# A change to a kernel

A Trainium2 kernel in raw Bass. Each change is traced through the code before it is run; then its result is given, and at the end why.

## The inputs

From the reference program:

~~~python
D_MODEL = 1024
BATCH = 1
SEQ = 512
DEPTH = 1
DEC_BATCH = 8
DEC_SEQ = 4
PAST_LEN = 4096
PAGE_SIZE = 128
MIX_DIM = D_MODEL
CONV_DIM = MIX_DIM // 2
CONV_HEADS = 8
CONV_WIDTH = 3
SSM_DIM = MIX_DIM - CONV_DIM
SSM_GROUP = 16
SSM_GROUPS = SSM_DIM // SSM_GROUP
SSM_STATE = 64
IN_DIM = 3 * CONV_DIM + SSM_DIM
N_EXPERT_GROUPS = 4
EXPERTS_PER_GROUP = 8
N_EXPERTS = N_EXPERT_GROUPS * EXPERTS_PER_GROUP
TOP_K = 2
D_EXPERT = D_MODEL // 4
N_MOD = 6
EPS = 1e-6
DT_MIN = 1e-3
DT_MAX = 1e-1
kernel_name = 'hymba_conv_s5_hmoe_adaln_step'
~~~

The reference program's inputs, by name, type and shape:

~~~text
x_prompt: float32 [1, 512, 1024]
x_sample: float32 [8, 4, 1024]
state_conv: float32 [1, 8, 2, 512]
state_ssm_re: float32 [1, 8, 32, 64]
state_ssm_im: float32 [1, 8, 32, 64]
c_prompt: float32 [1, 1024]
c_sample: float32 [8, 1024]
w_ada: float32 [1, 1024, 6144]
b_ada: float32 [1, 6144]
norm1_g: float32 [1, 1024]
norm2_g: float32 [1, 1024]
w_in: float32 [1, 1024, 2048]
conv_w: float32 [1, 3, 512]
lambda_re: float32 [1, 32, 64]
lambda_im: float32 [1, 32, 64]
log_dt: float32 [1, 32]
ssm_b_re: float32 [1, 32, 64, 16]
ssm_b_im: float32 [1, 32, 64, 16]
ssm_c_re: float32 [1, 32, 16, 64]
ssm_c_im: float32 [1, 32, 16, 64]
ssm_d: float32 [1, 512]
w_glu: float32 [1, 512, 512]
b_glu: float32 [1, 512]
out_norm_conv_g: float32 [1, 512]
out_norm_ssm_g: float32 [1, 512]
w_out: float32 [1, 1024, 1024]
w_router_group: float32 [1, 1024, 4]
b_router_group: float32 [1, 4]
w_router_expert: float32 [1, 4, 1024, 8]
b_router_expert: float32 [1, 4, 8]
w_expert_gate: float32 [1, 32, 1024, 256]
w_expert_up: float32 [1, 32, 1024, 256]
w_expert_down: float32 [1, 32, 256, 1024]
final_norm_g: float32 [1024]
~~~

## The kernel

This version passes the check below. Parts that the changes do not touch are left out, as marked.

~~~python
from contextlib import ExitStack
import math
# ... lines 3 to 8 stand in the diff
ACT = mybir.ActivationFunctionType
AX_X = mybir.AxisListType.X
P = 128
D = 1024
KT = D // P
NP_TOK, NB, NS = 512, 8, 4
NS_TOK = NB * NS
TOK = NP_TOK + NS_TOK
TILES = [(0, 128), (128, 128), (256, 128), (384, 128), (512, 32)]
ROWS = 1 + NB
FT = 4
# ... lines 20 to 23 left out
GR, GH, ST = 32, 16, 64
NJ = GR // 2
# ... lines 26 to 38 stand in the diff
STREAM = ([("ada", c) for c in range(4)] + [("in", c) for c in range(4)]
          + [("ada", c) for c in range(4, 12)] + [("glu", 0), ("out", 0), ("out", 1)])
BLOCK_OF = {name: n for n, name in enumerate(STREAM)}
def bank_jobs():
# ... lines 43 to 57 left out
    jobs += [("YT", (f, h), "v") for f in range(FT) for h in range(2)]
# ... lines 59 to 68 left out
JOB_OF = {(name, key): n for n, (name, key, _) in enumerate(JOBS)}
def emptied(n):
    owner = JOBS[n][2]
    return owner, sum(o == owner for _, _, o in JOBS[:n + 1])
def build(nc, t):
    ctx = ExitStack()
# ... lines 75 to 80 stand in the diff
            n = 1
            for s in shape:
                n *= s
            words = n if dt != BF16 else (n + 1) // 2
            v = arena[0:rows, KB(k):KB(k) + words]
            if dt != F32:
                v = v.bitcast(dt)
            if len(shape) == 1:
                return v
# ... lines 90 to 103 stand in the diff
        rot_w = [at(56, NJ, NC), at(60, NJ, NC)]
        g2_row = at(48, D, rows=ROWS)
        mod_out = at(52, 2, 512, rows=ROWS)
# ... lines 107 to 113 stand in the diff
        x_tok = at(96, 5, D)
        g_sb = at(96, GR, CH * GH, rows=GH)
        y_conv = at(96, FT, TOK)
        cv_p = at(105, FT, 2 + NP_TOK)
        cv_s = at(113.125, FT, NB, 2 + NS)
        h2T = [at(105, KT, P), at(109, KT, P)]
        hT = at(116, KT, TOK)
        gates = at(116, 4, D)
        WT = [at(133, NJ, P), at(141, NJ, P)]
        gates_s = at(133, 4, D, rows=NS_TOK)
        CA = [at(149, NJ, CH + 1, GH), at(158, NJ, CH + 1, GH)]
        u_ph = at(167, FT, CH, UC)
        x1 = at(149, 5, D)
        fg = at(169, D)
        par = at(177, 2560)
        u_pk = at(177, GR, UC)
        sg = at(177, FT, TOK)
        mod_row = at(187, 2 * D, rows=ROWS)
        E = [at(187, NJ, NC), at(191, NJ, NC)]
        yT = at(187, FT, TOK)
        h2 = [at(187, D), at(191, D)]
# ... lines 135 to 139 left out
        S = [at(195, NJ, UC), at(200, NJ, UC)]
        sq = at(195.5, FT, TOK)
        sqc = at(105, FT, TOK)
        ident = at(205, P)
# ... lines 144 to 158 left out
        cnt = small[:, 425:430]
# ... lines 160 to 176 left out
        dt_, x_, k_, r_, mag, ang, sin_a, sin_h, cos_a, den, am1, fr, fi = (par_at(NJ) for _ in range(13))
        bits_ = par_at(NJ).bitcast(I32)
        ph = [[par_at(NJ) for i in range(2)] for r in range(2)]
        assert off[0] <= 2560
        wr = at(114.5, KT, NG + NE)
# ... lines 182 to 191 left out
        posm = at(98, 5, NE)
        tri = at(98.75, P, dt=BF16)
        ones_b = at(99, P, dt=BF16)
        iota = at(99.25, P)
        vtok = at(99.75, 5, NE, 2, dt=BF16)
        vt = at(100.5, 5, 4)
        w32 = at(101, NE)
        w4 = at(101.25, NG)
# ... lines 200 to 214 stand in the diff
        junk = at(32, D)
# ... lines 216 to 219 left out
        bank_full = sem("bank_full")
# ... lines 221 to 237 left out
        mix_a, x1_ready = sem("mix_a"), sem("x1_ready")
        ss_x1, rstd1_ready, h2_ready = sem("ss_x1"), sem("rstd1_ready"), sem("h2_ready")
# ... lines 240 to 254 stand in the diff
        acc_ready, ss_x2, rstd2_ready = sem("acc_ready"), sem("ss_x2"), sem("rstd2_ready")
        y_ready, y_out = sem("y_ready"), [sem("y_out0"), sem("y_out1")]
        mod_d = nc.dram_tensor("mod_rows", [ROWS, 4, D], F32, kind="Internal").ap()
        h2_d = nc.dram_tensor("h2_rows", [TOK, D], F32, kind="Internal").ap()
        y_d = nc.dram_tensor("expert_rows", [2 * TOK, D], F32, kind="Internal").ap()
        def job(name, key=0):
            return JOB_OF[(name, key)]
        def bank(n):
            return banks[n % 8]
        def wait_full(eng, n):
            eng.wait_ge(bank_full, n + 1)
        def wait_emptied(eng, n):
            owner, count = emptied(n)
            eng.wait_ge(bank_free[owner], count)
        def block_value(n):
            return 16 * (n // NBUF + 1)
        def last_job_of(n):
            kind, c = STREAM[n]
            if kind == "ada":
                return job("ada", c)
# ... lines 275 to 283 stand in the diff
            for i, (t0, n) in enumerate(TILES):
                src = t["x_prompt"][t0:t0 + n, :] if i < 4 else t["x_sample"]
                sp.dma_start(x_tok[0:n, i, :], src).then_inc(x_in[i], 16)
            for n, (kind, c) in enumerate(STREAM):
                b = n % NBUF
                if kind == "ada" and c >= 4:
                    if c >= 4 + NBUF:
                        wait_emptied(sp, job("ada", c - NBUF))
                    sp.dma_start(ada_bias[:, c % NBUF, :], t["b_ada"][:, 512 * c:512 * c + 512]).then_inc(bias_in[c % NBUF], 16)
                if n >= NBUF:
                    wait_full(sp, last_job_of(n - NBUF))
# ... lines 295 to 324 stand in the diff
                dst = t["y_prompt"][t0:t0 + n, :] if i < 4 else t["y_sample"]
                sp.dma_start(dst, x2[i % 2][0:n, :]).then_inc(y_out[i % 2], 16)
            sp.wait_ge(pass_open, passes + 1)
            for i, (t0, n) in enumerate(TILES):
                if i >= 2:
                    sp.wait_ge(acc_ready, i - 1)
                sp.dma_start(y01[i % 2][0:n], y_d[2 * t0:2 * (t0 + n), :].rearrange("(t k) d -> t k d", k=2)).then_inc(y_in[i % 2], 16)
# ... lines 332 to 335 left out
            sp.wait_ge(y_out[0], 16 * 3)
            sp.wait_ge(y_out[1], 16 * 2)
        @block.gpsimd
        def _(pool):
# ... lines 340 to 365 left out
            pool.sem_inc(w_ready, 1)
# ... lines 367 to 397 left out
            for i, (t0, n) in enumerate(TILES):
                src = t["x_prompt"][t0:t0 + n, :] if i < 4 else t["x_sample"]
                pool.dma_start(x1[0:n, i, :], src).then_inc(x_again, 16)
# ... lines 401 to 405 left out
            for i, (t0, n) in enumerate(TILES):
                pool.wait_ge(ss_x1, i + 1)
                power(rstd[0:n, i:i + 1], ms[0:n, i:i + 1], ms[0:n, i:i + 1], D, rstd1_ready)
                pool.wait_ge(h2_ready, i + 1)
                pool.dma_start(h2_d[t0:t0 + n, :], h2[i % 2][0:n, :]).then_inc(h2_stored[i % 2], 16)
            pool.wait_ge(x1_ready, 10)
            link(pool.memset(tri, 1.0))
            link(pool.affine_select(out=tri, in_=tri, compare_op=ALU.is_gt, fill=0.0, base=0,
                                    pattern=[[1, P]], channel_multiplier=-1))
            link(pool.memset(ones_b, 1.0))
            for out, pattern, base, mult in ((iota, [[1, P]], 0, 0), (w32, [[-1, NE]], NE, 0),
                                             (w4, [[-1, NG]], NG, 0), (tok_id, [[P, 5]], 0, 1)):
                link(pool.iota(out, pattern=pattern, base=base, channel_multiplier=mult,
                               allow_small_or_imprecise_dtypes=True))
            pool.sem_inc(moe_consts, 1)
            wait_full(pool, job("rl", 4))
            for b in range(2):
                link(pool.memset(xg[b], 0.0))
            pool.wait_ge(h2_stored[0], 16 * 3)
# ... lines 425 to 457 stand in the diff
            pool.wait_ge(state_out, 16 * 4)
        @block.scalar
        def _(act):
# ... lines 461 to 469 left out
            for dst, src in loads:
                act.dma_start(dst, src).then_inc(par_in, 16)
# ... lines 472 to 474 left out
            for i, (t0, n) in enumerate(TILES):
# ... lines 476 to 500 left out
            src = bank(n)[:, 0:FT * NS_TOK].rearrange("p (f b s) -> p f s b", f=FT, b=NB)
# ... lines 502 to 566 left out
            for i in range(6):
                if i < 5:
                    rows = TILES[i][1]
                    for h in range(2):
                        n = job("mc", (i, h))
                        wait_full(act, n)
                        if i > 0:
                            act.wait_ge(x1_ready, 2 * i - 1 + h)
                        ins = nc.scalar.activation(mix_t[h][0:rows, :], bank(n)[0:rows, :], ACT.Copy,
                                                   scale=rstd_m[0:rows, i:i + 1])
                        done(ins)
                    act.wait_ge(x1_ready, 2 * i + 2)
# ... lines 579 to 582 left out
                if i > 0:
# ... lines 584 to 586 left out
                    for h in range(2):
                        n = job("hT", (i - 1, h))
                        wait_full(act, n)
                        done(nc.scalar.activation(h2T[(i - 1) % 2][:, 4 * h:4 * h + 4, 0:rows],
                                                  bank(n)[:, :].rearrange("p (k n) -> p k n", k=4)[:, :, 0:rows], ACT.Copy))
            act.wait_ge(lg_ready, 1)
            nc.scalar.activation(ex, ex, ACT.Exp).then_inc(ex_ready, 1)
            act.wait_ge(d_ready, 1)
# ... lines 595 to 631 stand in the diff
                    act.wait_ge(ss_x2, i)
                nc.scalar.activation(junk[0:n, :], x1[0:n, i, :], ACT.Square, accum_out=ms[0:n, i:i + 1]).then_inc(ss_x2, 1)
        @block.vector
        def _(dve):
# ... lines 636 to 648 left out
            def ts(out, a, s1, op0, s2=None, op1=None):
                if op1 is None:
                    link(V.tensor_scalar(out, a, s1, None, op0))
                else:
                    link(V.tensor_scalar(out, a, s1, s2, op0, op1))
            def stt(out, a, s, b, op0, op1):
                link(V.scalar_tensor_tensor(out=out, in0=a, scalar=s, in1=b, op0=op0, op1=op1))
# ... lines 656 to 719 left out
            def ada_rows(c):
# ... lines 721 to 738 left out
                dve.sem_inc(mod_row_ready, 1)
            dve.sem_inc(bbar_ready, 1)
# ... lines 741 to 744 left out
            dve.sem_inc(w_ready, 1)
# ... lines 746 to 770 left out
            dve.sem_inc(hs_ready, 1)
# ... lines 772 to 774 left out
            dve.sem_inc(ca_ready, 1)
# ... lines 776 to 793 left out
            dve.sem_inc(setup_done, 1)
# ... lines 795 to 816 left out
            dve.sem_inc(scan_done, 1)
# ... lines 818 to 834 left out
            dve.sem_inc(cv_ready, 1)
# ... lines 836 to 849 left out
            dve.sem_inc(conv_done, 1)
# ... lines 851 to 856 left out
            dve.sem_inc(states_ready, 1)
            for f in range(FT):
# ... lines 859 to 870 left out
                dve.sem_inc(yT_ready, 1)
# ... lines 872 to 876 left out
            dve.sem_inc(ysm_ready, 1)
# ... lines 878 to 880 left out
            dve.sem_inc(ymix_ready, 1)
# ... lines 882 to 887 left out
            dve.sem_inc(msm_ready, 1)
# ... lines 889 to 893 left out
            for i in range(6):
                if i < 5:
                    rows = TILES[i][1]
                    gt = gates if i < 4 else gates_s
                    for h in range(2):
# ... lines 899 to 906 left out
                        V.tensor_tensor(x1[0:rows, i, cols], x1[0:rows, i, cols], m, ALU.add).then_inc(x1_ready, 1)
# ... lines 908 to 922 left out
            col = lambda c: gm[:, :, c:c + 1]
# ... lines 924 to 926 left out
            V.tensor_tensor(ex, lg, wide(0, NG), ALU.subtract).then_inc(lg_ready, 1)
# ... lines 928 to 941 left out
            V.tensor_tensor(wk[:, :, 0:1], col(4), col(2), ALU.subtract).then_inc(d_ready, 1)
# ... lines 943 to 947 left out
            link(V.tensor_reduce(col(6), ex, AX_X, ALU.add))
            dve.wait_ge(dex_ready, 1)
            ts(col(7), wk[:, :, 0:1], 1.0, ALU.add)
            tt(col(6), col(6), col(7), ALU.mult)
            link(V.reciprocal(col(6), col(6)))
            tt(wk[:, :, 1:2], wk[:, :, 0:1], col(6), ALU.mult)
            link(V.tensor_copy(wk[:, :, 0:1], col(6)))
            link(V.tensor_scalar(vti[:, :, 0], tok_id, 2, None, ALU.arith_shift_right))
            link(V.tensor_scalar(vti[:, :, 1], tok_id, 3, None, ALU.bitwise_and))
            ts(vt[:, :, 1], vti[:, :, 1], 2.0, ALU.mult, 1.0, ALU.add)
            link(V.tensor_copy(vt[:, :, 0], vti[:, :, 0]))
            link(V.tensor_copy(vtok[:, :, :, 0], vt[:, :, 0:1].to_broadcast([P, 5, NE])))
            tt(vtok[:, :, :, 1], m2, vt[:, :, 1:2].to_broadcast([P, 5, NE]), ALU.add)
            n = job("pos")
            wait_full(dve, n)
            link(V.tensor_reduce(cnt[:, 0:1], bank(n)[:, 5 * NE:6 * NE], AX_X, ALU.max))
# ... lines 964 to 1033 stand in the diff
                gt = (gates if i < 4 else gates_s)[0:rows, 3, :]
                dve.wait_ge(y_in[i % 2], 16 * (i // 2 + 1))
                a_ = acc[i % 2][0:rows, :]
                ts(a_, y01[i % 2][0:rows, 0, :], wk[0:rows, i, 0:1], ALU.mult)
                stt(a_, y01[i % 2][0:rows, 1, :], wk[0:rows, i, 1:2], a_, ALU.mult, ALU.add)
# ... lines 1039 to 1053 left out
        def _(pe):
            mm = nc.tensor.matmul
# ... lines 1056 to 1208 left out
            for i in range(6):
# ... lines 1210 to 1218 left out
                if i > 0:
                    rows = TILES[i - 1][1]
                    pe.wait_ge(h2_ready, i)
                    for h in range(2):
                        n, bk = open_job("hT", (i - 1, h))
                        for k in range(4):
                            kk = 4 * h + k
                            ins = nc.tensor.transpose(bk[:, P * k:P * k + rows], h2[(i - 1) % 2][0:rows, P * kk:P * (kk + 1)],
                                                      ident[0:rows, 0:rows])
# ... lines 1228 to 1231 left out
                    for k in range(KT):
                        ins = mm(bk[0:rows, 0:NG + NE], h2T[(i - 1) % 2][:, k, 0:rows], wr[:, k, :],
                                 start=(k == 0), stop=(k == KT - 1))
# ... lines 1235 to 1237 left out
            for i in range(6):
                out = bk[:, NE * i:NE * (i + 1)]
                for j in range(min(i, 4) + 1):
                    own = j == i
                    ins = mm(out, tri if own else ones_b, mask_b[:, j, :], start=(j == 0), stop=(j == min(i, 4)))
            fill(n, ins)
            wait_emptied(pe, job("pos"))
# ... lines 1245 to 1311 stand in the diff
    import numpy as np
# ... lines 1313 to 1324 left out
    w_in = x["w_in"][0].reshape(D, 4, 512)[:, [3, 1, 2, 0], :].reshape(D, 4 * 512)
    c = np.concatenate([x["c_prompt"], x["c_sample"]], 0)
    gate_up = np.concatenate([x["w_expert_gate"][0], x["w_expert_up"][0]], 2)
    gate_up = gate_up.reshape(NE, KT, P, 2 * DE).transpose(0, 2, 1, 3).reshape(NE, P, KT * 2 * DE)
    down = x["w_expert_down"][0].reshape(NE, 2, P, D).transpose(0, 2, 1, 3).reshape(NE, P, 2 * D)
    router = np.concatenate([x["w_router_group"][0], x["w_router_expert"][0].transpose(1, 0, 2).reshape(D, NE)], 1)
    b_router = np.concatenate([x["b_router_group"][0], x["b_router_expert"][0].reshape(NE)])
    vectors = [x["ssm_d"][0], x["b_glu"][0], x["out_norm_conv_g"][0], x["out_norm_ssm_g"][0], *x["conv_w"][0]]
    arrays = {
        "x_prompt": x["x_prompt"][0], "x_sample": x["x_sample"].reshape(NS_TOK, D),
# ... lines 1335 to 1371 left out
~~~

## The check

Each version is built for the chip and then run in the instruction-level simulator with its race detector on. The run must end, and the outputs must be finite and agree with the reference within bounds. A version can fail by a data race, a semaphore race, a deadlock, NaN or inf, wrong values, a read of memory that it has not written, or a refusal by the build. The simulator fills memory that was never written with NaN and refuses most reads of bytes that still belong to an earlier tile.

## Change 1, to the kernel above

~~~diff
--- before.py
+++ after.py
@@ -3,6 +3,7 @@
 import concourse.bass as bass
 from concourse import mybir
 F32 = mybir.dt.float32
+F32R = mybir.dt.float32r
 BF16 = mybir.dt.bfloat16
 I32 = mybir.dt.int32
 ALU = mybir.AluOpType
@@ -26,13 +27,17 @@
 NG, NE_G = 4, 8
 NE = NG * NE_G
 DE = 256
-RANKS = TOK // P + 1
+CAP = 64
+RANKS = -(-TOK // CAP)
 EPS = 1e-6
 BIG = 1.0e30
 CHUNK = KT * 512
 EXPERT = KT * 2 * DE + 2 * D
 NBUF = 3
-NSLOT = 4
+NSLOT = 3
+BODY = 6
+HEAD = 4
+SPAN = (NE - HEAD) // BODY
 OOB = 4096.0
 def KB(k):
     return int(256 * k)
@@ -75,6 +80,7 @@
     with ctx:
         def sem(name):
             return ctx.enter_context(nc.semaphore(name))
+        arena_start = -(-nc.sbuf_base // 32) * 32
         arena = ctx.enter_context(nc.sbuf_tensor("arena", [P, KB(207.5)], F32))
         banks = [ctx.enter_context(nc.psum_tensor(f"bank{b}", [P, 512], F32)) for b in range(8)]
         def at(k, *shape, rows=P, dt=F32):
@@ -90,14 +96,20 @@
             names = "abcd"[:len(shape)]
             return v.rearrange(f"p ({' '.join(names)}) -> p {' '.join(names)}",
                                **{names[i]: shape[i] for i in range(1, len(shape))})
+        def rounded(name, k, words):
+            return nc.alloc_sbuf_tensor_at(name, [P, words], F32R, offset=arena_start + 4 * KB(k))[:, :]
         def bc3(v, shape):
             for _ in range(len(shape) - v.ndim):
                 v = v.unsqueeze(v.ndim)
             return v.to_broadcast(shape)
         block_buf = [at(16 * b, KT, 512) for b in range(NBUF)]
-        slot = [at(24 * s, EXPERT) for s in range(NSLOT)]
-        slot_in = [s[:, 0:KT * 512].rearrange("p (k n) -> p k n", k=KT) for s in slot]
-        slot_down = [s[:, KT * 512:EXPERT].rearrange("p (k n) -> p k n", k=2) for s in slot]
+        SLOT_AT = (72, 48, 24)
+        slot = [at(k, EXPERT) for k in SLOT_AT]
+        PARTS = [(0, 4 * 512), (4 * 512, 8 * 512), (8 * 512, 8 * 512 + D), (8 * 512 + D, EXPERT)]
+        raw = [[s[:, a:b] for a, b in PARTS] for s in slot]
+        lo = [[rounded(f"lo{s}_{n}", SLOT_AT[s] + a / 256, b - a) for n, (a, b) in enumerate(PARTS)] for s in range(NSLOT)]
+        hi = [[rounded(f"hi{h}_{n}", k, b - a) for n, (k, (a, b)) in enumerate(zip(ks, PARTS))]
+              for h, ks in enumerate(((0, 8, 16, 20), (116, 133, 124, 141)))]
         w_p = [at(48, NJ, CH, GH), at(56, NJ, CH, GH)]
         u_cm = at(48, GR, CH, GH, rows=UC)
         rot_a, rot_b = at(48, NJ, NC), at(52, NJ, NC)
@@ -107,7 +119,7 @@
         y_cm = at(48, CH, GR, GH, rows=YC)
         g1_row = at(64, D, rows=ROWS)
         X = [at(64, NJ, NB + 1 + NC), at(68.6875, NJ, NB + 1 + NC)]
-        mix_t = [at(64, 512), at(66, 512)]
+        mix_t = [at(32, 512), at(34, 512)]
         ada_bias = at(73.5, NBUF, 512, rows=ROWS)
         first_bias = at(121, 4 * 512, rows=ROWS)
         T = at(80, GR, CH * GH)
@@ -200,15 +212,16 @@
         wk = at(101.5, 5, 2)
         vti = at(101.75, 5, 2, dt=I32)
         tok_id = at(101.875, 5, dt=I32)
-        onehot = [at(102, 5, P, dt=BF16), at(103.25, 5, P, dt=BF16)]
-        idx = at(104.5, 4, 2, dt=I32)
-        idxf = at(104.75, 4)
-        xg = [at(105, D), at(109, D)]
-        xgT = [at(181, KT, P), at(185, KT, P)]
-        yo = [at(189, D), at(193, D)]
-        gate_s = [at(197, DE), at(198, DE)]
-        he = [at(199, DE), at(200, DE)]
-        heT = at(201, 2, P)
+        onehot = [at(102, 5, CAP, dt=BF16), at(103.25, 5, CAP, dt=BF16)]
+        idx = at(104.5, BODY, 2, rows=CAP, dt=I32)
+        idxf = at(104.75, 4, rows=CAP)
+        xg = [at(105, D, rows=CAP), at(109, D, rows=CAP)]
+        xh = [rounded("xh0", 181, KT * CAP), rounded("xh1", 183, KT * CAP)]
+        xl = [rounded("xl0", 185, KT * CAP), rounded("xl1", 187, KT * CAP)]
+        yo = [at(189, D, rows=CAP), at(193, D, rows=CAP)]
+        gate_s = [at(197, DE, rows=CAP), at(198, DE, rows=CAP)]
+        he = [at(199, DE, rows=CAP), at(200, DE, rows=CAP)]
+        heh, hel = rounded("heh", 201, 2 * CAP), rounded("hel", 201.5, 2 * CAP)
         y01 = [at(0, 2, D), at(8, 2, D)]
         acc = [at(16, D), at(20, D)]
         x2 = [at(24, D), at(28, D)]
@@ -240,15 +253,19 @@
         h2_stored = [sem("h2_stored0"), sem("h2_stored1")]
         lg_ready, ex_ready, d_ready, dex_ready = sem("lg_ready"), sem("ex_ready"), sem("d_ready"), sem("dex_ready")
         moe_consts, mask_ready, route_ready = sem("moe_consts"), sem("mask_ready"), sem("route_ready")
-        slot_full = [sem(f"slot_full{s}") for s in range(NSLOT)]
+        in_full = [sem(f"in_full{s}") for s in range(NSLOT)]
+        down_full = [sem(f"down_full{s}") for s in range(NSLOT)]
+        hi_in_ready, lo_in_ready = sem("hi_in_ready"), sem("lo_in_ready")
+        hi_down_ready, lo_down_ready = sem("hi_down_ready"), sem("lo_down_ready")
         oh_ready, idx_done, idx_ready = sem("oh_ready"), sem("idx_done"), sem("idx_ready")
         gathered = [sem("gathered0"), sem("gathered1")]
         scattered = [sem("scattered0"), sem("scattered1")]
         rows_go = sem("rows_go")
         idx_step, h0_in, hs_ready = sem("idx_step"), sem("h0_in"), sem("hs_ready")
-        tr_done, xgT_ready = sem("tr_done"), sem("xgT_ready")
+        tr_done, xh_ready, xl_ready = sem("tr_done"), sem("xh_ready"), sem("xl_ready")
+        turn_go = sem("turn_go")
         gu_done, gs_ready, he_ready = sem("gu_done"), sem("gs_ready"), sem("he_ready")
-        heT_done, heT_ready = sem("heT_done"), sem("heT_ready")
+        heT_done, heh_ready, hel_ready = sem("heT_done"), sem("heh_ready"), sem("hel_ready")
         down_done, yo_ready = sem("down_done"), sem("yo_ready")
         pass_open = sem("pass_open")
         y_in = [sem("y_in0"), sem("y_in1")]
@@ -275,9 +292,15 @@
             if kind == "in":
                 return job(("zus", "zcs", "zvs", "zbs")[c])
             return job("gls") if kind == "glu" else job("ms", (4, c))
-        def after(eng, s, p, k):
-            if not (isinstance(k, int) and k == 0):
-                eng.wait_ge(s, p * NE + k)
+        def number(g, c):
+            return c if g is None else g * BODY + c
+        def count(p, g, c, per=1, each=1):
+            whole = each * (NE // per) * p + each * (c // per)
+            return whole if g is None else whole + g * (each * (BODY // per))
+        def arrived(p, g, c):
+            uses = len(range(c % NSLOT, NE, NSLOT))
+            value = p * (16 * uses) + 16 * (c // NSLOT + 1)
+            return value if g is None else value + g * (16 * (BODY // NSLOT))
         block = ctx.enter_context(nc.Block())
         @block.sync
         def _(sp):
@@ -295,30 +318,40 @@
                 kts = FT if kind == "glu" else KT
                 src = t["w_glu"] if kind == "glu" else t["w_" + kind][c]
                 sp.dma_start(block_buf[b][:, 0:kts, :], src.rearrange("p (k n) -> p k n", k=kts)).then_inc(block_in[b], 16)
-            def load_first(sp, mixer_over=None):
-                for e in range(NSLOT):
-                    s = (e + 3) % NSLOT
-                    if e == 1 and mixer_over:
-                        mixer_over()
-                    sp.dma_start(slot[s], t["w_exp"][e]).then_inc(slot_full[s], 16)
-            def load_rest(sp, p):
-                with sp.Fori(1, NE // NSLOT) as g:
-                    for i in range(NSLOT):
-                        s = (i + 3) % NSLOT
-                        sp.wait_ge(down_done, p * NE + g * NSLOT + (i - 3))
-                        src = t["w_exp"][bass.ds(g * NSLOT + i, 1)].rearrange("e p n -> (e p) n")
-                        sp.dma_start(slot[s], src).then_inc(slot_full[s], 16)
+            def load(s, e):
+                src = t["w_exp"][e] if isinstance(e, int) else t["w_exp"][bass.ds(e, 1)].rearrange("e p n -> (e p) n")
+                return ((slot[s][:, 0:KT * 512], src[:, 0:KT * 512], in_full[s], gu_done),
+                        (slot[s][:, KT * 512:EXPERT], src[:, KT * 512:EXPERT], down_full[s], down_done))
+            def load_first(s):
+                for dst, src, full, _ in load(s, s):
+                    sp.dma_start(dst, src).then_inc(full, 16)
+            def load_next(p, g, c):
+                k = c if g is None else g * NSLOT + c
+                for dst, src, full, used in load(c % NSLOT, k):
+                    sp.wait_ge(used, p * NE + (c - NSLOT + 1) + (0 if g is None else g * NSLOT))
+                    sp.dma_start(dst, src).then_inc(full, 16)
+            def load_rest(p):
+                with sp.Fori(0, NE // NSLOT - 1) as g:
+                    for c in range(NSLOT, 2 * NSLOT):
+                        load_next(p, g, c)
+                for c in range(NE - NE % NSLOT, NE):
+                    load_next(p, None, c)
             wait_full(sp, job("Y", (3, 1)))
             sp.wait_ge(states_ready, 1)
-            load_first(sp, lambda: sp.wait_ge(x1_ready, 10))
-            load_rest(sp, 0)
+            load_first(0)
+            wait_full(sp, job("YT", (3, 1)))
+            load_first(1)
+            sp.wait_ge(x1_ready, 10)
+            load_first(2)
+            load_rest(0)
             sp.wait_ge(route_ready, 1)
             passes = sp.value_load(npass[0:1, 0:1], min_val=1, max_val=RANKS)
             with sp.If(passes > 1):
                 with sp.Fori(1, passes) as p:
                     sp.wait_ge(pass_open, p + 1)
-                    load_first(sp)
-                    load_rest(sp, p)
+                    for s in range(NSLOT):
+                        load_first(s)
+                    load_rest(p)
             def store_y(i):
                 t0, n = TILES[i]
                 sp.wait_ge(y_ready, i + 1)
@@ -425,33 +458,37 @@
             pool.wait_ge(h2_stored[1], 16 * 2)
             pool.wait_ge(route_ready, 1)
             passes = pool.value_load(npass[0:1, 0:1], min_val=1, max_val=RANKS)
-            def gather(p, k, n):
-                pool.wait_ge(idx_ready, p * NE + k + 1)
-                if not (isinstance(k, int) and k < 2):
-                    pool.wait_ge(tr_done, p * NE + k - 1)
+            def gather(p, g, c):
+                pool.wait_ge(idx_ready, count(p, g, c + 1))
+                if g is not None or c >= 2:
+                    pool.wait_ge(tr_done, count(p, g, c - 1))
                 pool.sem_inc(rows_go, 1)
                 pool.indirect_dma_start(
-                    out=xg[n % 2], out_offset=None, in_=h2_d[:, :],
-                    in_offset=bass.IndirectOffsetOnAxis(ap=idx[:, n % 4, 1:2], axis=0),
-                    bounds_check=TOK - 1, oob_is_err=False).then_inc(gathered[n % 2], 16)
-            def scatter(p, k, n):
-                pool.wait_ge(yo_ready, p * NE + k + 1)
+                    out=xg[c % 2], out_offset=None, in_=h2_d[:, :],
+                    in_offset=bass.IndirectOffsetOnAxis(ap=idx[:, c % BODY, 1:2], axis=0),
+                    bounds_check=TOK - 1, oob_is_err=False).then_inc(gathered[c % 2], 16)
+            def scatter(p, g, c):
+                pool.wait_ge(yo_ready, count(p, g, c + 1))
                 pool.sem_inc(rows_go, 1)
                 pool.indirect_dma_start(
-                    out=y_d[:, :], in_=yo[n % 2], in_offset=None,
-                    out_offset=bass.IndirectOffsetOnAxis(ap=idx[:, n % 4, 0:1], axis=0),
-                    bounds_check=2 * TOK - 1, oob_is_err=False).then_inc(scattered[n % 2], 16)
+                    out=y_d[:, :], in_=yo[c % 2], in_offset=None,
+                    out_offset=bass.IndirectOffsetOnAxis(ap=idx[:, c % BODY, 0:1], axis=0),
+                    bounds_check=2 * TOK - 1, oob_is_err=False).then_inc(scattered[c % 2], 16)
+            def step(p, g, c):
+                if g is not None or c >= 1:
+                    scatter(p, g, c - 1)
+                if g is not None or c + 3 < NE:
+                    gather(p, g, c + 3)
             with pool.Fori(0, passes) as p:
-                for n in range(4):
-                    gather(p, n, n)
-                    if n >= 2:
-                        scatter(p, n - 2, n - 2)
-                with pool.Fori(1, NE // 4) as g:
-                    for n in range(4):
-                        gather(p, g * 4 + n, n)
-                        scatter(p, g * 4 + (n - 2), n + 2)
-                for n in (NE - 2, NE - 1):
-                    scatter(p, n, n)
+                for c in range(3):
+                    gather(p, None, c)
+                for c in range(HEAD):
+                    step(p, None, c)
+                with pool.Fori(0, SPAN) as g:
+                    for c in range(HEAD, HEAD + BODY):
+                        step(p, g, c)
+                for c in range(HEAD + BODY * SPAN, NE + 1):
+                    step(p, None, c)
             for i, (t0, n) in enumerate(TILES):
                 pool.wait_ge(ss_x2, i + 1)
                 power(rstd[0:n, i:i + 1], ms[0:n, i:i + 1], ms[0:n, i:i + 1], D, rstd2_ready)
@@ -595,37 +632,65 @@
             nc.scalar.activation(wk[:, :, 0:1], wk[:, :, 0:1], ACT.Exp).then_inc(dex_ready, 1)
             act.wait_ge(route_ready, 1)
             passes = act.value_load(npass[0:1, 0:1], min_val=1, max_val=RANKS)
-            def x_out(p, k, n):
-                act.wait_ge(tr_done, p * NE + k + 1)
-                if not (isinstance(k, int) and k < 2):
-                    act.wait_ge(gu_done, p * NE + k - 1)
-                nc.scalar.activation(xgT[n % 2][:, 0:4, :].rearrange("p k n -> p (k n)"), banks[0][:, :], ACT.Copy)
-                nc.scalar.activation(xgT[n % 2][:, 4:8, :].rearrange("p k n -> p (k n)"), banks[1][:, :], ACT.Copy).then_inc(xgT_ready, 1)
-            def silu(p, k, n):
-                act.wait_ge(gu_done, p * NE + k + 1)
-                if not (isinstance(k, int) and k < 2):
-                    act.wait_ge(he_ready, p * NE + k - 1)
-                nc.scalar.activation(gate_s[n % 2], banks[2 + n % 2][:, 0:DE], ACT.Silu).then_inc(gs_ready, 1)
-            def heT_out(p, k):
-                act.wait_ge(heT_done, p * NE + k + 1)
-                nc.scalar.activation(heT.rearrange("p k n -> p (k n)"), banks[4][:, 0:2 * P], ACT.Copy).then_inc(heT_ready, 1)
-            def step(p, k, n, first=False, last=False):
-                if not first:
-                    heT_out(p, k - 1)
-                silu(p, k, n)
-                if not last:
-                    x_out(p, k + 1, n + 1)
+            def copy(out, src):
+                return nc.scalar.activation(out, src, ACT.Copy)
+            def hi_in(p, g, c):
+                act.wait_ge(in_full[c % NSLOT], arrived(p, g, c))
+                if g is not None or c >= 2:
+                    act.wait_ge(gu_done, count(p, g, c - 1))
+                for part in range(2):
+                    copy(hi[c % 2][part], raw[c % NSLOT][part]).then_inc(hi_in_ready, 1)
+            def hi_down(p, g, c):
+                act.wait_ge(down_full[c % NSLOT], arrived(p, g, c))
+                if g is not None or c >= 2:
+                    act.wait_ge(down_done, count(p, g, c - 1))
+                for part in (2, 3):
+                    copy(hi[c % 2][part], raw[c % NSLOT][part]).then_inc(hi_down_ready, 1)
+            def x_hi(p, g, c):
+                act.wait_ge(tr_done, count(p, g, c + 1))
+                if g is not None or c >= 2:
+                    act.wait_ge(gu_done, count(p, g, c - 1))
+                copy(xh[c % 2], banks[c % 2][:, :]).then_inc(xh_ready, 1)
+            def silu(p, g, c):
+                act.wait_ge(gu_done, count(p, g, c + 1))
+                if g is not None or c >= 2:
+                    act.wait_ge(he_ready, count(p, g, c - 1))
+                nc.scalar.activation(gate_s[c % 2], banks[2 + c % 2][0:CAP, 0:DE], ACT.Silu).then_inc(gs_ready, 1)
+            def he_hi(p, g, c):
+                act.wait_ge(heT_done, count(p, g, c + 1))
+                if g is not None or c >= 1:
+                    act.wait_ge(down_done, count(p, g, c))
+                copy(heh, banks[4][:, 0:2 * CAP]).then_inc(heh_ready, 1)
+            def y_out_of_psum(p, g, c):
+                act.wait_ge(down_done, count(p, g, c + 1))
+                if g is not None or c >= 2:
+                    act.wait_ge(scattered[c % 2], count(p, g, c, per=2, each=16))
+                copy(yo[c % 2][:, 0:512], banks[6][0:CAP, :])
+                copy(yo[c % 2][:, 512:1024], banks[7][0:CAP, :]).then_inc(yo_ready, 1)
+            def step(p, g, c):
+                if g is not None or c + 1 < NE:
+                    hi_in(p, g, c + 1)
+                if g is not None or c >= 1:
+                    he_hi(p, g, c - 1)
+                if g is not None or c < NE:
+                    hi_down(p, g, c)
+                    silu(p, g, c)
+                if g is not None or c >= 1:
+                    y_out_of_psum(p, g, c - 1)
+                if g is not None or c + 2 < NE:
+                    x_hi(p, g, c + 2)
             with act.Fori(0, passes) as p:
                 act.wait_ge(pass_open, p + 1)
-                x_out(p, 0, 0)
-                for n in range(4):
-                    step(p, n, n, first=(n == 0))
-                with act.Fori(1, NE // 4 - 1) as g:
-                    for n in range(4):
-                        step(p, g * 4 + n, n)
-                for n in range(NE - 4, NE):
-                    step(p, n, n, last=(n == NE - 1))
-                heT_out(p, NE - 1)
+                hi_in(p, None, 0)
+                for c in range(2):
+                    x_hi(p, None, c)
+                for c in range(HEAD):
+                    step(p, None, c)
+                with act.Fori(0, SPAN) as g:
+                    for c in range(HEAD, HEAD + BODY):
+                        step(p, g, c)
+                for c in range(HEAD + BODY * SPAN, NE + 1):
+                    step(p, None, c)
             for i, (t0, n) in enumerate(TILES):
                 act.wait_ge(acc_ready, i + 1)
                 if i > 0:
@@ -964,70 +1029,93 @@
             done(V.scalar_tensor_tensor(out=posm, in0=bank(n)[:, 0:5 * NE].rearrange("p (i e) -> p i e", e=NE), scalar=1.0,
                                         in1=mask, op0=ALU.add, op1=ALU.mult))
             ts(posm, posm, -1.0, ALU.add)
-            ts(cnt[:, 1:2], cnt[:, 0:1], float(P), ALU.is_gt, 1.0, ALU.add)
+            ts(cnt[:, 1:2], cnt[:, 0:1], float(CAP), ALU.is_gt, 1.0, ALU.add)
             for r in range(2, RANKS):
                 out = npass if r == RANKS - 1 else cnt[:, 1:2]
-                stt(out, cnt[:, 0:1], float(P * r), cnt[:, 1:2], ALU.is_gt, ALU.add)
+                stt(out, cnt[:, 0:1], float(CAP * r), cnt[:, 1:2], ALU.is_gt, ALU.add)
             dve.sem_inc(route_ready, 1)
             passes = dve.value_load(npass[0:1, 0:1], min_val=1, max_val=RANKS)
             def step_link(ins, s, value):
                 ins.then_inc(s, 1)
                 dve.wait_ge(s, value)
-            def one_hot(p, k, n):
-                if not (isinstance(k, int) and k < 2):
-                    dve.wait_ge(idx_done, p * NE + k - 1)
-                src = posm[:, :, k:k + 1] if isinstance(k, int) else posm[:, :, bass.ds(k, 1)]
-                V.tensor_tensor(onehot[n % 2], iota.unsqueeze(1).to_broadcast([P, 5, P]),
-                                src.to_broadcast([P, 5, P]), ALU.is_equal).then_inc(oh_ready, 1)
-            def indices(p, k, n):
-                dve.wait_ge(idx_done, p * NE + k + 1)
-                base = (p * NE + k) * 4
-                ps_ = banks[5][:, 0:2]
-                step_link(V.tensor_scalar(idxf[:, 0:1], ps_[:, 0:1], 8.0, None, ALU.mult), idx_step, base + 1)
-                step_link(V.tensor_tensor(idxf[:, 1:2], idxf[:, 0:1], ps_[:, 1:2], ALU.add), idx_step, base + 2)
-                step_link(V.tensor_scalar(idxf[:, 2:3], idxf[:, 1:2], 0.0, OOB - 1.0, ALU.is_equal, ALU.mult), idx_step, base + 3)
-                step_link(V.scalar_tensor_tensor(out=idx[:, n % 4, 0:1], in0=idxf[:, 1:2], scalar=-1.0, in1=idxf[:, 2:3],
-                                                 op0=ALU.add, op1=ALU.add), idx_step, base + 4)
-                V.tensor_scalar(idx[:, n % 4, 1:2], idx[:, n % 4, 0:1], 1, None, ALU.arith_shift_right).then_inc(idx_ready, 1)
-            def gate_up(p, k, n):
-                dve.wait_ge(gs_ready, p * NE + k + 1)
-                if not (isinstance(k, int) and k < 2):
-                    dve.wait_ge(heT_done, p * NE + k - 1)
-                V.tensor_tensor(he[n % 2], gate_s[n % 2], banks[2 + n % 2][:, DE:2 * DE], ALU.mult).then_inc(he_ready, 1)
-            def y_evac(p, k, n):
-                dve.wait_ge(down_done, p * NE + k + 1)
-                if not (isinstance(k, int) and k < 2):
-                    dve.wait_ge(scattered[n % 2], p * (8 * NE) + used(k, n))
-                V.tensor_copy(yo[n % 2][:, 0:512], banks[6][:, :])
-                V.tensor_copy(yo[n % 2][:, 512:1024], banks[7][:, :]).then_inc(yo_ready, 1)
-            def used(k, n):
-                if isinstance(k, int):
-                    return 16 * (k // 2)
-                return (k - n % 2) * 8
-            def step(p, k, n, first=False, ahead=True):
-                if ahead:
-                    one_hot(p, k + 2, n + 2)
-                gate_up(p, k, n)
-                if not first:
-                    y_evac(p, k - 1, n - 1)
-                if ahead:
-                    indices(p, k + 2, n + 2)
+            def one_hot(p, g, c):
+                if g is not None or c >= 2:
+                    dve.wait_ge(idx_done, count(p, g, c - 1))
+                k = number(g, c)
+                src = posm[:, :, k:k + 1] if g is None else posm[:, :, bass.ds(k, 1)]
+                V.tensor_tensor(onehot[c % 2], iota[:, 0:CAP].unsqueeze(1).to_broadcast([P, 5, CAP]),
+                                src.to_broadcast([P, 5, CAP]), ALU.is_equal).then_inc(oh_ready, 1)
+            def indices(p, g, c):
+                dve.wait_ge(idx_done, count(p, g, c + 1))
+                if g is not None or c >= BODY:
+                    dve.wait_ge(scattered[c % 2], count(p, g, c - BODY + 2, per=2, each=16))
+                at_ = lambda n: count(p, g, c, each=4) + n
+                ps_ = banks[5][0:CAP, 0:2]
+                row, token = idx[:, c % BODY, 0:1], idx[:, c % BODY, 1:2]
+                step_link(V.tensor_scalar(idxf[:, 0:1], ps_[:, 0:1], 8.0, None, ALU.mult), idx_step, at_(1))
+                step_link(V.tensor_tensor(idxf[:, 1:2], idxf[:, 0:1], ps_[:, 1:2], ALU.add), idx_step, at_(2))
+                step_link(V.tensor_scalar(idxf[:, 2:3], idxf[:, 1:2], 0.0, OOB - 1.0, ALU.is_equal, ALU.mult), idx_step, at_(3))
+                step_link(V.scalar_tensor_tensor(out=row, in0=idxf[:, 1:2], scalar=-1.0, in1=idxf[:, 2:3],
+                                                 op0=ALU.add, op1=ALU.add), idx_step, at_(4))
+                V.tensor_scalar(token, row, 1, None, ALU.arith_shift_right).then_inc(idx_ready, 1)
+            def lo_in(p, g, c, part):
+                dve.wait_ge(hi_in_ready, count(p, g, c, each=2) + part + 1)
+                ins = V.tensor_tensor(lo[c % NSLOT][part], raw[c % NSLOT][part], hi[c % 2][part].bitcast(F32), ALU.subtract)
+                if part == 1:
+                    ins.then_inc(lo_in_ready, 1)
+            def lo_down(p, g, c):
+                for part in (2, 3):
+                    dve.wait_ge(hi_down_ready, count(p, g, c, each=2) + part - 1)
+                    ins = V.tensor_tensor(lo[c % NSLOT][part], raw[c % NSLOT][part], hi[c % 2][part].bitcast(F32), ALU.subtract)
+                ins.then_inc(lo_down_ready, 1)
+            def x_lo(p, g, c):
+                dve.wait_ge(xh_ready, count(p, g, c + 1))
+                V.tensor_tensor(xl[c % 2], banks[c % 2][:, :], xh[c % 2].bitcast(F32), ALU.subtract).then_inc(xl_ready, 1)
+            def he_out(p, g, c):
+                dve.wait_ge(gs_ready, count(p, g, c + 1))
+                if g is not None or c >= 2:
+                    dve.wait_ge(heT_done, count(p, g, c - 1))
+                V.tensor_tensor(he[c % 2], gate_s[c % 2], banks[2 + c % 2][0:CAP, DE:2 * DE], ALU.mult).then_inc(he_ready, 1)
+            def he_lo(p, g, c):
+                dve.wait_ge(heh_ready, count(p, g, c + 1))
+                V.tensor_tensor(hel, banks[4][:, 0:2 * CAP], heh.bitcast(F32), ALU.subtract).then_inc(hel_ready, 1)
+            def step(p, g, c):
+                if g is not None or c + 3 < NE:
+                    one_hot(p, g, c + 3)
+                if g is not None or c + 1 < NE:
+                    lo_in(p, g, c + 1, 0)
+                if g is not None or c >= 1:
+                    he_lo(p, g, c - 1)
+                if g is not None or c + 1 < NE:
+                    lo_in(p, g, c + 1, 1)
+                if g is not None or c < NE:
+                    he_out(p, g, c)
+                    lo_down(p, g, c)
+                if g is not None or c + 2 < NE:
+                    x_lo(p, g, c + 2)
+                if g is not None or c + 3 < NE:
+                    indices(p, g, c + 3)
             dve.sem_inc(pass_open, 1)
             with dve.Fori(0, passes) as p:
-                for n in range(2):
-                    one_hot(p, n, n)
-                    indices(p, n, n)
-                for n in range(4):
-                    step(p, n, n, first=(n == 0))
-                with dve.Fori(1, NE // 4 - 1) as g:
-                    for n in range(4):
-                        step(p, g * 4 + n, n)
-                for n in range(NE - 4, NE):
-                    step(p, n, n, ahead=(n < NE - 2))
-                y_evac(p, NE - 1, NE - 1)
+                for c in range(2):
+                    one_hot(p, None, c)
+                    indices(p, None, c)
+                one_hot(p, None, 2)
+                indices(p, None, 2)
+                for part in range(2):
+                    lo_in(p, None, 0, part)
+                for c in range(2):
+                    x_lo(p, None, c)
+                for c in range(HEAD):
+                    step(p, None, c)
+                with dve.Fori(0, SPAN) as g:
+                    for c in range(HEAD, HEAD + BODY):
+                        step(p, g, c)
+                for c in range(HEAD + BODY * SPAN, NE + 1):
+                    step(p, None, c)
                 for b in range(2):
                     dve.wait_ge(scattered[b], p * (8 * NE) + 8 * NE)
-                V.tensor_scalar(iota, iota, float(P), None, ALU.add).then_inc(pass_open, 1)
+                V.tensor_scalar(iota, iota, float(CAP), None, ALU.add).then_inc(pass_open, 1)
                 dve.wait_ge(pass_open, p + 2)
             def add_up(i):
                 rows = TILES[i][1]
@@ -1245,67 +1333,89 @@
             wait_emptied(pe, job("hT", (4, 1)))
             pe.wait_ge(route_ready, 1)
             passes = pe.value_load(npass[0:1, 0:1], min_val=1, max_val=RANKS)
-            def find(p, k, n):
-                pe.wait_ge(oh_ready, p * NE + k + 1)
-                after(pe, idx_ready, p, k)
+            def find(p, g, c):
+                pe.wait_ge(oh_ready, count(p, g, c + 1))
+                if g is not None or c >= 1:
+                    pe.wait_ge(idx_ready, count(p, g, c))
+                k = number(g, c)
                 for i in range(5):
-                    v = vtok[:, i, k, :] if isinstance(k, int) else vtok[:, i, bass.ds(k, 1), :].rearrange("p o v -> p (o v)")
-                    ins = mm(banks[5][:, 0:2], onehot[n % 2][:, i, :], v, start=(i == 0), stop=(i == 4))
+                    v = vtok[:, i, k, :] if g is None else vtok[:, i, bass.ds(k, 1), :].rearrange("p o v -> p (o v)")
+                    ins = mm(banks[5][0:CAP, 0:2], onehot[c % 2][:, i, :], v, start=(i == 0), stop=(i == 4))
                 ins.then_inc(idx_done, 1)
-            def turn(p, k, n):
-                pe.wait_ge(gathered[n % 2], p * (8 * NE) + (16 * (k // 2 + 1) if isinstance(k, int) else (k - n % 2) * 8 + 16))
-                after(pe, xgT_ready, p, k)
+            def turn(p, g, c):
+                pe.wait_ge(gathered[c % 2], count(p, g, c + 2, per=2, each=16))
+                if g is not None or c >= 2:
+                    pe.wait_ge(xl_ready, count(p, g, c - 1))
+                pe.sem_inc(turn_go, 1)
                 for h in range(KT):
-                    ins = nc.tensor.transpose(banks[h // 4][:, P * (h % 4):P * (h % 4 + 1)], xg[n % 2][:, P * h:P * (h + 1)], ident)
+                    ins = nc.tensor.transpose(banks[c % 2][:, CAP * h:CAP * (h + 1)], xg[c % 2][:, P * h:P * (h + 1)],
+                                              ident[0:CAP, 0:CAP])
                 ins.then_inc(tr_done, 1)
-            def gate_up(p, k, n):
-                s = (n + 3) % NSLOT
-                pe.wait_ge(slot_full[s], p * (4 * NE) + (16 * (k // 4 + 1) if isinstance(k, int) else (k - n % 4) * 4 + 16))
-                pe.wait_ge(xgT_ready, p * NE + k + 1)
-                if not (isinstance(k, int) and k < 2):
-                    pe.wait_ge(he_ready, p * NE + k - 1)
-                for h in range(KT):
-                    ins = mm(banks[2 + n % 2][:, :], xgT[n % 2][:, h, :], slot_in[s][:, h, :], start=(h == 0), stop=(h == KT - 1))
-                ins.then_inc(gu_done, 1)
-            def turn_he(p, k, n):
-                pe.wait_ge(he_ready, p * NE + k + 1)
-                after(pe, heT_ready, p, k)
+            def gate_up(p, g, c, which):
+                b, s = c % 2, c % NSLOT
+                out = banks[2 + b][0:CAP, :]
+                if which == "hi":
+                    pe.wait_ge(xl_ready, count(p, g, c + 1))
+                    pe.wait_ge(hi_in_ready, count(p, g, c + 1, each=2))
+                    if g is not None or c >= 2:
+                        pe.wait_ge(he_ready, count(p, g, c - 1))
+                    terms = [(x, hi[b]) for x in (xh[b], xl[b])]
+                else:
+                    pe.wait_ge(lo_in_ready, count(p, g, c + 1))
+                    terms = [(xh[b], lo[s])]
+                for n, (x, w) in enumerate(terms):
+                    for h in range(KT):
+                        ins = mm(out, x[:, CAP * h:CAP * (h + 1)], w[h // 4][:, 512 * (h % 4):512 * (h % 4 + 1)],
+                                 start=(which == "hi" and n == 0 and h == 0), stop=(which == "lo" and h == KT - 1))
+                if which == "lo":
+                    ins.then_inc(gu_done, 1)
+            def turn_he(p, g, c):
+                pe.wait_ge(he_ready, count(p, g, c + 1))
+                if g is not None or c >= 1:
+                    pe.wait_ge(hel_ready, count(p, g, c))
+                pe.sem_inc(turn_go, 1)
                 for h in range(2):
-                    ins = nc.tensor.transpose(banks[4][:, P * h:P * (h + 1)], he[n % 2][:, P * h:P * (h + 1)], ident)
+                    ins = nc.tensor.transpose(banks[4][:, CAP * h:CAP * (h + 1)], he[c % 2][:, P * h:P * (h + 1)],
+                                              ident[0:CAP, 0:CAP])
                 ins.then_inc(heT_done, 1)
-            def down(p, k, n):
-                s = (n + 3) % NSLOT
-                pe.wait_ge(heT_ready, p * NE + k + 1)
-                after(pe, yo_ready, p, k)
-                for c in range(2):
-                    for h in range(2):
-                        ins = mm(banks[6 + c][:, :], heT[:, h, :], slot_down[s][:, h, 512 * c:512 * c + 512],
-                                 start=(h == 0), stop=(h == 1))
+            def down(p, g, c):
+                b, s = c % 2, c % NSLOT
+                pe.wait_ge(hel_ready, count(p, g, c + 1))
+                pe.wait_ge(lo_down_ready, count(p, g, c + 1))
+                if g is not None or c >= 1:
+                    pe.wait_ge(yo_ready, count(p, g, c))
+                for col in range(2):
+                    for n, (x, w) in enumerate(((heh, hi[b]), (hel, hi[b]), (heh, lo[s]))):
+                        for h in range(2):
+                            ins = mm(banks[6 + col][0:CAP, :], x[:, CAP * h:CAP * (h + 1)], w[2 + h][:, 512 * col:512 * col + 512],
+                                     start=(n == 0 and h == 0), stop=(n == 2 and h == 1))
                 ins.then_inc(down_done, 1)
-            def step(p, k, n, first=False, turn_next=True, find_next=True):
-                if not first:
-                    turn_he(p, k - 1, n - 1)
-                gate_up(p, k, n)
-                if not first:
-                    down(p, k - 1, n - 1)
-                if turn_next:
-                    turn(p, k + 1, n + 1)
-                if find_next:
-                    find(p, k + 2, n + 2)
+            def step(p, g, c):
+                if g is not None or c < NE:
+                    gate_up(p, g, c, "hi")
+                if g is not None or c >= 1:
+                    turn_he(p, g, c - 1)
+                if g is not None or c < NE:
+                    gate_up(p, g, c, "lo")
+                if g is not None or c >= 1:
+                    down(p, g, c - 1)
+                if g is not None or c + 2 < NE:
+                    turn(p, g, c + 2)
+                if g is not None or c + 3 < NE:
+                    find(p, g, c + 3)
             with pe.Fori(0, passes) as p:
                 pe.wait_ge(pass_open, p + 1)
-                for n in range(2):
-                    find(p, n, n)
-                turn(p, 0, 0)
-                for n in range(4):
-                    step(p, n, n, first=(n == 0))
-                with pe.Fori(1, NE // 4 - 1) as g:
-                    for n in range(4):
-                        step(p, g * 4 + n, n)
-                for n in range(NE - 4, NE):
-                    step(p, n, n, turn_next=(n < NE - 1), find_next=(n < NE - 2))
-                turn_he(p, NE - 1, NE - 1)
-                down(p, NE - 1, NE - 1)
+                for c in range(3):
+                    find(p, None, c)
+                for c in range(2):
+                    turn(p, None, c)
+                for c in range(HEAD):
+                    step(p, None, c)
+                with pe.Fori(0, SPAN) as g:
+                    for c in range(HEAD, HEAD + BODY):
+                        step(p, g, c)
+                for c in range(HEAD + BODY * SPAN, NE + 1):
+                    step(p, None, c)
 OUTS = {"y_prompt": (NP_TOK, D), "y_sample": (NS_TOK, D), "o_conv_p": (P, FT, 2), "o_conv_s": (P, FT, NB, 2),
         "o_ssm_p": (P, 2 * NJ), "o_ssm_s": (P, 2 * NJ * NB)}
 def kernel(**inputs):
~~~

### Trace

1. Hunks in diff order.
   - Names: `F32R`, `CAP = 64`, `RANKS = 9`, `NSLOT = 3`, `BODY = 6`, `HEAD = 4`, `SPAN = 4`.
   - Memory: `arena_start` and `rounded` place float32r tensors over the arena. Slots move to 72, 48, 24, and `lo` overlays them. `hi[0]` is at 0..24; `hi[1]` is at 116, 133, 124, 141.
   - `mix_t` moves from 64/66 to 32/34.
   - Routing buffers shrink to 64 rows; `xh`, `xl`, `heh`, `hel` replace `xgT`, `heT`.
   - Semaphores: `slot_full` splits into `in_full` and `down_full`; the hi/lo semaphores and `turn_go` appear.
   - Helpers `number`, `count`, `arrived` replace `after`.
   - Sync loads: three slots, the second one released early.
   - The GpSimd, ScalarE, VectorE and TensorE expert loops are rewritten. ScalarE takes over the `yo` copies.

2. Helpers. `count(p,g,c)` gives 32p + c + 6g. With `per=2, each=16` it gives 256p + 16*(c//2) + 48g, and six experts scatter 3*16 = 48 per parity, so it agrees. `arrived` at c = 4, g = 0 gives 16*2 = 32 for slot 1, which is its second load. At c = 9, g = 3 (expert 27) it gives 64 + 96 = 160, the tenth load of slot 0. Slots 0 and 1 see 11 loads a pass and slot 2 sees 10; `uses` gives 11, 11, 10. The counts hold.

3. Trips. HEAD covers 0..3, four trips cover 4..27, the tail covers 28..32. In the tail each `c + 3 < NE` style test drops absent experts. The last trip, g = 3, c = 9, issues `indices` for expert 30, and the tail issues 31. No expert is skipped or doubled.

4. Loads. `load_rest` runs g = 0..8 with c = 3..5, which is experts 3..29, then 30 and 31. Expert 3 waits for `gu_done >= 1`, the finish of expert 0 in slot 0. Expert 29 (c = 5, g = 8) waits for 3 + 24 = 27, the finish of expert 26. The finishing matmul reads `lo`, and that waits for VectorE, whose subtract read `raw`. Both parts of the slot are therefore free.

5. Does `hi[1]` destroy gates still needed at the end? `gates` spans 116..132 and the final addition reads row 3, at 128..132. `hi[1]` uses 116..124 and 124..128. `gates_s` row 3 is 145..149; `hi[1]` uses 133..141 and 141..145. Both rows survive. Rows 0 to 2 are overwritten only after ScalarE passes `act.wait_ge(route_ready, 1)`, behind VectorE's x1 work in program order.

6. Expert PSUM. `turn` writes bank c%2, 8*64 = 512 columns, exactly one bank. Before c = 2 it waits for `xl_ready >= 1`, and `x_lo` is the last reader, having waited for `xh_ready`. `gate_up` opens its group once and the "lo" half continues it; `turn_he` in between uses bank 4, so its clearing cannot touch banks 2 or 3. `down` waits for `yo_ready` before banks 6 and 7. ScalarE and VectorE reads of bank c%2 and bank 4 are in sequence through `xh_ready` and `heh_ready`. No collision shows.

7. Index and row buffers. `idx` has six entries, and expert 6 waits for `scattered[0] >= 16`, the scatter of expert 0. `xg[c%2]` waits for `tr_done >= c-1`. `yo[c%2]` waits for the scatter two experts back. `heh` waits for `down_done >= c`, and `hel` follows `heh_ready`, so it inherits that. These close.

8. Early load of slot 1 at 48..72. It waits for the full mark of `("YT",(3,1))` after states are ready. The old `mix_t` at 64..68 lay in this range, so moving it has a reason. Question: are the new bytes 32..36 free while `mix_t` lives, which is the six-trip x1 loop?

9. Owners of 32..48 then. `block_buf = [at(16 * b, KT, 512)]` puts buffer 2 at 32..48. `STREAM` holds ada 0..3 (n = 0..3), in 0..3 (4..7), ada 4..11 (8..15), glu (16), out 0 (17), out 1 (18). With `b = n % NBUF`: glu in buffer 1 at 16..32, out 0 in buffer 2 at 32..48, out 1 in buffer 0 at 0..16. For `out`, `kts = KT = 8`, so out 0 fills all of 32..48, with slice k = 0 at 32..34 and k = 1 at 34..36. Glu, with `kts = FT`, fills only 16..24, so the free gap is 24..32, not 32..36.

10. How long is out 0 live? `last_job_of` for `out` returns `job("ms", (4, c))`: its last reader belongs to tile 4. `mix_t[0]` is first written at tile 0: `wait_full(act, n)` on `("mc",(0,0))`, then `activation(mix_t[h][0:rows, :], bank(n)...)`. That overwrites `w_out` slice k = 0, columns 0..511, in 32..34; `mix_t[1]` overwrites k = 1. TensorE still has the `mc` and `ms` products of tiles 1..4 to form from that block. Lines 1210 to 1218 are left out, so which half each job takes is not visible, but the slices k = 0, 1 must enter the product of every tile.

11. Does anything order ScalarE's write against those reads? ScalarE waits only for the full mark of one `mc` job and, for i > 0, `x1_ready` at 2i-1+h; neither covers tile 4's matmuls. In the other direction TensorE waits for its bank to be emptied, which ties a matmul to the job eight back. A tile has about seven visible jobs (two mc, two ms, two hT, one rl), so tile 1's first product need not wait for tile 0's `mix_t` write. The Trainium skill's architecture overview says engines run in parallel and synchronise only through semaphores, so these two accesses are unordered. Reads that do come later would get mixed outputs for weights, giving wrong values as well.

12. Could the old use of `junk = at(32, D)` vouch for 32..36? The printed Square into it stands in the final loop, after the expert passes, when the weights are dead. It does not close the question.

13. Weighing. The expert pipeline traces clean in its counts and buffers. The moved `mix_t` lies over live `w_out` columns, written by ScalarE while TensorE reads them, with no semaphore between. The race comes before any comparison of outputs; wrong values would be the second symptom. The forecast is a data race at `mix_t` against block buffer 2 in the output projection.

Verdict before the run: it fails with a data race (chance of passing: 4 in 100).

### Result

The version failed with a data race.

~~~text
RaceCondition: Single-core race (core 0)
READ(arena) without proper synchronization with prior op WRITE(arena) which is Activation instruction #98, but this READ is only synchronized with Activation instructions through #97.
Prior Instruction I-956 : ACT Activation wait:S[bank_full]>=105 out=[dt.float32@arena_set+8192:[[53120, 128], [1, 512]]] in=[dt.float32@bank0_set:[[512, 128], [1, 512]], 0, dt.float32@arena_set+53012:[[53120, 128], [1, 1]], 0] func=ActivationFunctionType.Copy  update:S[bank_free_act]++1
Current Instruction I-4434 :  PE Matmult wait:S[bank_free_act]>=53 out=[dt.float32@bank4_set:[[512, 128], [1, 512]]] in=[dt.float32@arena_set+8192:[[53120, 128], [1, 512]], dt.float32@arena_set+24704:[[53120, 128], [1, 128]]] start_tensor_calc=True stop_tensor_calc=False tile_size=(128, 128) tile_position=(0, 0) 
~~~

## Trying a fix

Steps 9 to 11 found this. Byte 8192 of a partition is 32 KB: `mix_t[0]`, written by Activation #98 (I-956), still `w_out` slice 0 for Matmult I-4434. Moving both `mix_t` halves into 24..28, above glu's 16..24, leaves slot 1's early load intact.

~~~diff
--- before.py
+++ after.py
@@ -120,5 +120,5 @@
         g1_row = at(64, D, rows=ROWS)
         X = [at(64, NJ, NB + 1 + NC), at(68.6875, NJ, NB + 1 + NC)]
-        mix_t = [at(32, 512), at(34, 512)]
+        mix_t = [at(24, 512), at(26, 512)]
         ada_bias = at(73.5, NBUF, 512, rows=ROWS)
         first_bias = at(121, 4 * 512, rows=ROWS)
~~~

Buffer 1's upper half was last read for stream entry 13, before the first mixer output fills. Slot 2 covers 24..48 but loads only after `x1_ready` reaches 10, when both `mix_t` buffers have been consumed. Left-out lines may hold another user of 24..28, and the expert pipeline, likely not reached by the failed run, may hide a second fault. Its printed counts trace clean, so passing is likelier than not. Chance of passing: 82 in 100.

The patched version passed the check.

The pass confirms that 24..28 is free for `mix_t` in the simulator, and the expert loops ran clean with it; it was not run on a chip. The patch cures the fault, adds no wait and keeps the early load of slot 1. "Byte 8192 of a partition" is wrong: 8192 counts float32 words, so the byte is 32768. The forecast's doubt about other users of 24..28 rested on left-out lines.

## Why change 1 failed

The rule, from the message and the Trainium skill's architecture overview: only semaphores order two engines' accesses to the same bytes. Before the change `mix_t` stood at 64..68, clear of all three block buffers, and the slot at 48..72 loaded only after `x1_ready` reached 10.

A chip would be harmed by the failing version: later tiles would multiply by mixer outputs left in place of `w_out`.

The trace in hindsight. The forecast before the first run was right, and steps 9 to 11 decided it.

Step 11's "about seven visible jobs" is a tile's total, not the distance for this pair. Tile 0's `hT` and `rl` jobs are issued only in the loop's next trip, under `if i > 0`. The message's banks 0 and 4 fit a distance of four, likely two `mc` and two `ms`. The conclusion stands, since four is under eight.

Step 9's free gap, 24..32, is where the patched version puts `mix_t`, and the run bears it out.

Steps 10 and 11 leaned on the omitted lines 1210 to 1218; the message confirms the read. The wrong values named as a second symptom share this cause, so the patched version lacks them.

To carry over. When a scratch buffer moves inside a hand-laid arena, work out from the load order which block occupies the new bytes and its last reader, then find what orders the first scratch write after that read, and what orders the next write of another owner after the last scratch read. Between two engines that order has to come through semaphores.
